# A change to a kernel

A Trainium2 kernel in Tile. Each change is traced through the code before it is run; then its result is given, and at the end why.

## The inputs

From the reference program:

~~~python
D_MODEL = 1024
BATCH = 1
SEQ = 512
DEPTH = 2
GRID_W = 64
CTX_LEN = 256
N_MOD = 6
N_BRANCH = 3
NORM_EPS = 1e-6
RNN_WIDTH = D_MODEL
RNN_BLOCKS = 16
RNN_BLOCK = RNN_WIDTH // RNN_BLOCKS
RNN_CONV = 4
RNN_PAD = (2, 1)
RNN_C = 8.0
ATTN_HEADS = 8
HEAD_DIM = 64
ATTN_WIDTH = ATTN_HEADS * 2 * HEAD_DIM
ROPE_PAIRS_AXIS = HEAD_DIM // 4
ROPE_BASE = 10000.0
Q_BLOCK = 128
CONV_WIDTH = D_MODEL
CONV_K = 31
CONV_PAD = ((CONV_K - 1) // 2, (CONV_K - 1) // 2)
D_FF = -(-8 * D_MODEL // (3 * 256)) * 256
OFF_RX = 0
OFF_K = OFF_RX + RNN_WIDTH
OFF_V = OFF_K + ATTN_WIDTH
CTX_COLS = OFF_V + ATTN_WIDTH
OFF_RG = CTX_COLS
OFF_Q = OFF_RG + RNN_WIDTH
OFF_CV = OFF_Q + ATTN_WIDTH
OFF_CG = OFF_CV + CONV_WIDTH
OFF_G = OFF_CG + CONV_WIDTH
IN_COLS = OFF_G + N_BRANCH * D_MODEL
kernel_name = 'hybrid_rglru_diffattn_conformer_dit'
~~~

The reference program's inputs, by name, type and shape:

~~~text
x: float32 [1, 512, 1024]
c: float32 [1, 1024]
ctx: float32 [1, 256, 1024]
c_ctx: float32 [1024]
w_mod: float32 [2, 1024, 6144]
b_mod: float32 [2, 6144]
g_norm1: float32 [2, 1024]
g_norm2: float32 [2, 1024]
w_in: float32 [2, 1024, 10240]
b_in: float32 [2, 10240]
rnn_conv_w: float32 [2, 4, 1024]
rnn_conv_b: float32 [2, 1024]
rnn_w_a: float32 [2, 2, 16, 64, 64]
rnn_b_a: float32 [2, 2, 1024]
rnn_w_x: float32 [2, 2, 16, 64, 64]
rnn_b_x: float32 [2, 2, 1024]
rnn_lambda: float32 [2, 2, 1024]
w_rnn_o: float32 [2, 1024, 1024]
lambda_qk: float32 [2, 4, 64]
g_subln: float32 [2, 128]
w_attn_o: float32 [2, 1024, 1024]
conv_dw_w: float32 [2, 31, 1024]
conv_dw_b: float32 [2, 1024]
conv_ln_g: float32 [2, 1024]
conv_ln_b: float32 [2, 1024]
w_conv_o: float32 [2, 1024, 1024]
w_out: float32 [2, 1024, 1024]
w_ffn_in: float32 [2, 1024, 5632]
w_ffn_out: float32 [2, 2816, 1024]
g_final: float32 [1024]
~~~

## The kernel

This version passes the check below.

~~~python
import math
from contextlib import ExitStack
import concourse.bass as bass
import concourse.tile as tile
from concourse import bass_utils, mybir
from concourse.masks import make_identity
from concourse._compat import with_exitstack
F32 = mybir.dt.float32
F32R = mybir.dt.float32r
AF = mybir.ActivationFunctionType
ALU = mybir.AluOpType
AX = mybir.AxisListType
PSUM = bass.MemoryType.PSUM
DRAM = bass.MemoryType.DRAM
P = 128
D = 1024
NB = D // P
S = 512
C = 256
TA = S + C
SEG = [(0, S), (S, C)]
DEPTH = 2
EPS = 1e-6
DFF = 2816
CK = 31
O_RX, O_K, O_V, O_RG, O_Q, O_CV, O_CG, O_G = [i * D for i in range(8)]
PG1, PG2, PBIN, PCB, PDB, PGF = 0, 8, 16, 96, 104, 112
PCW, PBA, PBX, PLM, PLG, PLB, PSL = 128, 160, 176, 192, 208, 216, 224
PDW, PBM = 256, 512
NP = 560
LEAD = 12
FILL = [[3, 3, 3, 3, 3, 3, 2, 2, 4, 2], [3, 3, 3, 3, 3, 3, 2, 2, 4, 2]]
FILL_RNN = [[0, 0, 0, 1, 1, 1, 1, 0], [0, 0, 0, 1, 1, 1, 1, 0]]
GELU = math.sqrt(2.0 / math.pi)
SH1, SC1, GA1, SH2, SC2, GA2 = range(6)
@with_exitstack
def kernel_body(ctx: ExitStack, tc: tile.TileContext, x, c, ctxt, c_ctx, w_mod, b_mod, g_norm1, g_norm2,
                       w_in, b_in, rnn_conv_w, rnn_conv_b, rnn_w_a, rnn_b_a, rnn_w_x, rnn_b_x, rnn_lambda, w_rnn_o,
                       lambda_qk, g_subln, w_attn_o, conv_dw_w, conv_dw_b, conv_ln_g, conv_ln_b, w_conv_o,
                       w_out, w_ffn_in, w_ffn_out, g_final, rope_c, rope_s, out, dbg=None):
    nc = tc.nc
    act, vec, pe, sy, gp = nc.scalar, nc.vector, nc.tensor, nc.sync, nc.gpsimd
    dbg = dbg or {}
    cp = ctx.enter_context(tc.tile_pool(name="cp", bufs=1))
    up = ctx.enter_context(tc.tile_pool(name="up", bufs=16))
    ap = ctx.enter_context(tc.tile_pool(name="ap", bufs=16))
    tp = ctx.enter_context(tc.tile_pool(name="tp", bufs=20))
    wp = ctx.enter_context(tc.tile_pool(name="wp", bufs=2))
    sp = ctx.enter_context(tc.tile_pool(name="sp", bufs=24))
    pp = ctx.enter_context(tc.tile_pool(name="pp", bufs=2, space=PSUM))
    dp = ctx.enter_context(tc.tile_pool(name="dp", bufs=1, space=DRAM))
    def ut():
        return up.tile([P, TA], F32R, tag="u", name="u")
    def at(dt=F32R):
        return ap.tile([P, TA], dt, tag="a", name="a")
    def tt(dt=F32):
        return tp.tile([P, 813], dt, tag="t", name="t")
    def ttr():
        return tt(F32R)
    def st(n=8):
        return sp.tile([P, 8], F32, tag="s", name="s")
    turn = [0]
    def sq():
        return pp.tile([P, 1024], F32, tag="sq", name="sq", bufs=2)
    def big():
        turn[0] = 0 if attn[0] else (turn[0] + 1) % 3
        return sq() if turn[0] else pp.tile([P, 1024], F32, tag="big", name="big", bufs=1)
    attn = [False]
    def small():
        return pp.tile([P, 512], F32, tag="small", name="small", bufs=2)
    def raw():
        return wp.tile([P, 1024], F32, tag="raw", name="raw", bufs=3)
    ident = cp.tile([P, P], F32, tag="ident", name="ident")
    make_identity(nc, ident)
    ones = cp.tile([P, P], F32, tag="ones", name="ones")
    gp.memset(ones, 1.0)
    meanv = cp.tile([P, 1], F32, tag="meanv", name="meanv")
    gp.memset(meanv, 1.0 / (32 * D))
    nmeanv = cp.tile([P, 1], F32, tag="nmeanv", name="nmeanv")
    gp.memset(nmeanv, -1.0 / (32 * D))
    epsv = cp.tile([P, 1], F32, tag="epsv", name="epsv")
    gp.memset(epsv, EPS)
    cosT = cp.tile([P, S], F32, tag="cosT", name="cosT")
    sinT = cp.tile([P, S], F32, tag="sinT", name="sinT")
    gws = [cp.tile([P, 4, P], F32, tag=f"gw{i}", name=f"gw{i}") for i in range(2)]
    for g in gws:
        gp.memset(g, 0.0)
    hres = [dp.tile([P, TA], F32, tag=f"hres{j}", name=f"hres{j}") for j in range(NB)]
    thg = [[dp.tile([P, TA], F32, tag=f"thg{r}_{j}", name=f"thg{r}_{j}") for j in range(NB)] for r in range(3)]
    vsp = [dp.tile([P, TA], F32, tag=f"vsp{j}", name=f"vsp{j}") for j in range(NB)]
    part = [dp.tile([P, TA], F32, tag=f"part{j}", name=f"part{j}") for j in range(NB)]
    sT = cp.tile([P, NB, 32], F32, tag="sT", name="sT")
    gp.memset(sT, 0.0)
    crow = raw()
    sy.dma_start(crow[0:8, 0:P], c.rearrange("o (b p) -> (o b) p", p=P))
    sy.dma_start(crow[8:16, 0:P], c_ctx.rearrange("(b p) -> b p", p=P))
    cps = small()
    pe.transpose(cps[:, 0:16], crow[0:16, 0:P], ident[0:16, 0:16])
    act.activation(sT[:, :, 0:2], cps[:, 0:16].rearrange("p (v b) -> p b v", v=2), AF.Silu)
    class L:
        pass
    def load_params(l):
        r = L()
        rt = raw()
        gp.memset(rt[:, 0:640], 0.0)
        def rows(g, r0, src, n):
            sy.dma_start(rt[r0:r0 + n, g * P:(g + 1) * P], src)
        def v1(a):
            return a.rearrange("(b p) -> b p", p=P)
        def v2(a):
            return a.rearrange("k (b p) -> (k b) p", p=P)
        rows(0, PG1, v1(g_norm1[l]), 8)
        rows(0, PG2, v1(g_norm2[l]), 8)
        rows(0, PBIN, v1(b_in[l]), 80)
        rows(0, PCB, v1(rnn_conv_b[l]), 8)
        rows(0, PDB, v1(conv_dw_b[l]), 8)
        rows(0, PGF, v1(g_final), 8)
        rows(1, PCW - P, v2(rnn_conv_w[l]), 32)
        rows(1, PBA - P, v2(rnn_b_a[l]), 16)
        rows(1, PBX - P, v2(rnn_b_x[l]), 16)
        rows(1, PLM - P, v2(rnn_lambda[l]), 16)
        rows(1, PLG - P, v1(conv_ln_g[l]), 8)
        rows(1, PLB - P, v1(conv_ln_b[l]), 8)
        rows(1, PSL - P, g_subln[l:l + 1], 1)
        dwr = v2(conv_dw_w[l])
        rows(2, 0, dwr[0:128], 128)
        rows(3, 0, dwr[128:248], 120)
        rows(4, 0, v1(b_mod[l]), 48)
        ps = big()
        for g in range(5):
            pe.transpose(ps[:, g * P:(g + 1) * P], rt[:, g * P:(g + 1) * P], ident)
        r.p = cp.tile([P, NP], F32, tag=f"par{l}", name=f"par{l}")
        vec.tensor_copy(r.p, ps[:, 0:NP])
        for c0, c1, f in ((PBIN + O_CG // P, PBIN + 80, 0.5), (PBA, PLM, 0.5), (PDW, PDW + 248, 0.5),
                          (PBIN + O_Q // P, PBIN + O_CV // P, 0.125)):
            vec.tensor_scalar_mul(r.p[:, c0:c1], r.p[:, c0:c1], f)
        lam_init = 0.8 - 0.6 * math.exp(-0.3 * l)
        r.sl = cp.tile([P, 1], F32, tag=f"sl{l}", name=f"sl{l}")
        vec.tensor_scalar_mul(r.sl, r.p[:, PSL:PSL + 1], 1.0 - lam_init)
        lm = r.p[:, PLM:PLM + 16]
        def t16(n):
            return cp.tile([P, 16], F32, tag=f"sf{n}", name=f"sf{n}")
        ab, w, z, z2, q = t16(0), t16(1), t16(2), t16(3), t16(4)
        act.activation(ab, lm, AF.Abs)
        act.activation(w, ab, AF.Exp, scale=-1.0)
        vec.tensor_scalar_add(z, w, 2.0)
        vec.reciprocal(z, z)
        vec.tensor_mul(z, z, w)
        vec.tensor_mul(z2, z, z)
        vec.tensor_scalar(q, z2, 1.0 / 17, 1.0 / 15, op0=ALU.mult, op1=ALU.add)
        for k in (13, 11, 9, 7, 5, 3):
            vec.tensor_mul(q, q, z2)
            vec.tensor_scalar_add(q, q, 1.0 / k)
        vec.tensor_mul(q, q, z2)
        vec.scalar_tensor_tensor(q, q, 1.0, z, op0=ALU.add, op1=ALU.mult)
        vec.tensor_scalar(w, lm, -1.0, 0.0, op0=ALU.mult, op1=ALU.max)
        vec.scalar_tensor_tensor(q, q, 2.0, w, op0=ALU.mult, op1=ALU.add)
        r.c2 = cp.tile([P, 16], F32, tag=f"c2{l}", name=f"c2{l}")
        r.c4 = cp.tile([P, 16], F32, tag=f"c4{l}", name=f"c4{l}")
        vec.tensor_scalar_mul(r.c2, q, -4.0)
        vec.tensor_scalar_mul(r.c4, q, -8.0)
        lq = raw()[:, 0:256]
        sy.dma_start(lq, lambda_qk[l:l + 1].rearrange("o a d -> o (a d)").to_broadcast([P, 256]))
        lpr = raw()[:, 0:P].rearrange("p (a d) -> p a d", a=2)
        l4 = lq.rearrange("p (a b d) -> p a b d", a=2, b=2)
        vec.tensor_mul(lpr, l4[:, :, 0, :], l4[:, :, 1, :])
        ls = st()
        vec.tensor_reduce(ls[:, 0:2], lpr, axis=AX.X, op=ALU.add)
        act.activation(ls[:, 0:2], ls[:, 0:2], AF.Exp)
        r.nl = cp.tile([P, 1], F32, tag=f"nl{l}", name=f"nl{l}")
        vec.tensor_sub(r.nl, ls[:, 1:2], ls[:, 0:1])
        vec.tensor_scalar_add(r.nl, r.nl, -lam_init)
        r.mod = cp.tile([P, 48, 2], F32, tag=f"mod{l}", name=f"mod{l}")
        r.A = [cp.tile([P, 8, 2], F32, tag=f"A{l}{i}", name=f"A{l}{i}") for i in range(2)]
        return r
    def mod_steps(l, r, ch):
        ps = small()
        for k in range(NB):
            rt = raw()
            sy.dma_start(rt, w_mod[l, k * P:(k + 1) * P, ch * D:(ch + 1) * D])
            for q in range(4):
                pe.matmul(ps[32 * q:32 * q + 32, 0:256], sT[:, k, :], rt[:, q * 256:(q + 1) * 256],
                          start=(k == 0), stop=(k == NB - 1))
            yield
        ev = tt()
        act.copy(ev[:, 0:256], ps[:, 0:256])
        ps2 = small()
        for h in range(2):
            pe.transpose(ps2[:, h * P:(h + 1) * P], ev[:, h * P:(h + 1) * P], ident)
        dst = r.mod[:, ch * 8:(ch + 1) * 8, :].rearrange("p (q h) v -> p h q v", h=2)
        src = ps2[:, 0:256].rearrange("p (h q r) -> p h q r", h=2, q=4)
        bm = r.p[:, PBM + ch * 8:PBM + (ch + 1) * 8].rearrange("p (q h) -> p h q", h=2)
        for v in range(2):
            vec.tensor_add(dst[:, :, :, v], src[:, :, :, v], bm)
        if ch in (SC1, SC2):
            i = 0 if ch == SC1 else 1
            g = r.p[:, (PG1, PG2)[i]:(PG1, PG2)[i] + 8]
            for v in range(2):
                vec.scalar_tensor_tensor(r.A[i][:, :, v], r.mod[:, ch * 8:(ch + 1) * 8, v], 1.0, g,
                                         op0=ALU.add, op1=ALU.mult)
    background = []
    def tick():
        while background:
            try:
                next(background[0])
                return
            except StopIteration:
                background.pop(0)
    def drain(g):
        while True:
            try:
                next(g)
            except StopIteration as e:
                return e.value
    def wload(w, r0, nk, c0):
        rt = raw()
        n = nk * P
        sy.dma_start(rt[:, 0:n].rearrange("p (k c) -> p k c", c=P),
                     w[r0:r0 + n, c0:c0 + P].rearrange("(k p) c -> p k c", p=P))
        return rt
    def wsplit(rt, nk, later=None):
        n = nk * P
        hi = wp.tile([P, 1024], F32R, tag="whi", name="whi")
        lo = wp.tile([P, 1024], F32R, tag="wlo", name="wlo")
        act.copy(hi[:, 0:n], rt[:, 0:n])
        if later is None:
            vec.tensor_sub(lo[:, 0:n], rt[:, 0:n], hi[:, 0:n].bitcast(F32))
        else:
            later.append(lambda: vec.tensor_sub(lo[:, 0:n], rt[:, 0:n], hi[:, 0:n].bitcast(F32)))
        return hi, lo
    def kstep(ps, x, hi, lo, k, nk, segs):
        ws = slice(k * P, (k + 1) * P)
        xh, xl = x
        for i, (a, b) in enumerate(((hi, xh), (hi, xl), (lo, xh))):
            for s0, n in segs:
                pe.matmul(ps[:, s0:s0 + n], a[:, ws], b[:, s0:s0 + n],
                          start=(k == 0 and i == 0), stop=(k == nk - 1 and i == 2))
    def gemm_steps(xs, w, r0, c0, segs):
        nk = len(xs)
        with tc.high_priority():
            hi, lo = wsplit(wload(w, r0, nk, c0), nk)
        ps = big()
        for k in range(nk):
            kstep(ps, xs[k], hi, lo, k, nk, segs)
            if k % 2 == 1 and k < nk - 1:
                yield 1
        tick()
        return ps
    def gemm(*args):
        return drain(gemm_steps(*args))
    def split(src, T, pool_tile, bias=0.0, scale=1.0):
        hi, lo = pool_tile(), pool_tile()
        if not isinstance(bias, float):
            act.activation(hi[:, 0:T], src, AF.Identity, bias=bias, scale=1.0)
            vec.scalar_tensor_tensor(lo[:, 0:T], src, bias, hi[:, 0:T].bitcast(F32), op0=ALU.add, op1=ALU.subtract)
        elif isinstance(scale, float) and scale == 1.0:
            act.copy(hi[:, 0:T], src)
            vec.tensor_sub(lo[:, 0:T], src, hi[:, 0:T].bitcast(F32))
        else:
            act.activation(hi[:, 0:T], src, AF.Identity, bias=0.0, scale=scale)
            vec.scalar_tensor_tensor(lo[:, 0:T], src, scale, hi[:, 0:T].bitcast(F32), op0=ALU.mult, op1=ALU.subtract)
        return hi, lo
    def colsum(fn, T, coef):
        segs = [s for s in SEG if s[0] < T]
        acc = big()
        for j in range(NB):
            b = fn(j)
            q = 32 * (j % 4)
            for s0, n in segs:
                pe.matmul(acc[q:q + 32, s0:s0 + n], ones[:, 0:32], b[:, s0:s0 + n], start=(j < 4), stop=(j >= 4))
        ev = tt()
        act.copy(ev[:, 0:T], acc[:, 0:T])
        ps = small()
        for b in range(T // P):
            pe.matmul(ps[:, b:b + 1], ev[:, b * P:(b + 1) * P], coef, start=True, stop=True)
        return ps[:, 0:T // P]
    def bcast(cols, T):
        ps = big()
        for b in range(T // P):
            dg = sp.tile([P, P], F32, tag="dg", name="dg", bufs=3)
            vec.tensor_scalar_mul(dg, ident, cols[:, b:b + 1])
            pe.matmul(ps[:, b * P:(b + 1) * P], ones, dg, start=True, stop=True)
        return ps
    def rstd_of(fn, T):
        ms = colsum(fn, T, meanv)
        n = T // P
        r = st()
        act.activation(r[:, 0:n], ms, AF.Sqrt, bias=epsv)
        r2 = st()
        vec.reciprocal(r2[:, 0:n], r[:, 0:n])
        return bcast(r2, T)
    def square(src, T):
        sq = tt()
        act.activation(sq[:, 0:T], src, AF.Square)
        return sq
    def norm_mod(h, T, r, i, segs):
        rs = rstd_of(lambda j: square(h[j][:, 0:T], T), T)
        sh = r.mod[:, (SH1, SH2)[i] * 8:(SH1, SH2)[i] * 8 + 8, :]
        us = []
        for j in range(NB):
            tmp = tt()
            hi, lo = ut(), ut()
            for v, (s0, n) in enumerate(segs):
                ss = slice(s0, s0 + n)
                vec.scalar_tensor_tensor(tmp[:, ss], h[j][:, ss], r.A[i][:, j, v:v + 1], rs[:, ss],
                                         op0=ALU.mult, op1=ALU.mult)
                act.activation(hi[:, ss], tmp[:, ss], AF.Identity, bias=sh[:, j, v:v + 1], scale=1.0)
                vec.scalar_tensor_tensor(lo[:, ss], tmp[:, ss], sh[:, j, v:v + 1], hi[:, ss].bitcast(F32),
                                         op0=ALU.add, op1=ALU.subtract)
            us.append((hi, lo))
        return us
    prm = [load_params(0)]
    h = [tt() for _ in range(NB)]
    for tb in range(6):
        xr = raw()
        sy.dma_start(xr, x[0, tb * P:(tb + 1) * P, :] if tb < 4 else ctxt[0, (tb - 4) * P:(tb - 3) * P, :])
        pst = big()
        for j in range(NB):
            pe.transpose(pst[:, j * P:(j + 1) * P], xr[:, j * P:(j + 1) * P], ident)
        for j in range(NB):
            if j < 4:
                act.copy(h[j][:, tb * P:(tb + 1) * P], pst[:, j * P:(j + 1) * P])
            else:
                vec.tensor_copy(h[j][:, tb * P:(tb + 1) * P], pst[:, j * P:(j + 1) * P])
    for j in range(NB):
        sy.dma_start(hres[j], h[j][:, 0:TA])
    drain(mod_steps(0, prm[0], 0))
    drain(mod_steps(0, prm[0], 1))
    sy.dma_start(cosT, rope_c)
    sy.dma_start(sinT, rope_s)
    for l in range(DEPTH):
        r = prm[l]
        co = l < DEPTH - 1
        T = TA if co else S
        segs = SEG if co else SEG[:1]
        def pb(off, b):
            i = PBIN + off // P + b
            return r.p[:, i:i + 1]
        def dump(name, ts, n):
            if name in dbg and l == dbg["l"]:
                for j, t in enumerate(ts):
                    o = t
                    if isinstance(t, tuple):
                        o = tt()
                        vec.tensor_add(o[:, 0:n], t[0][:, 0:n].bitcast(F32), t[1][:, 0:n].bitcast(F32))
                    sy.dma_start(dbg[name][j * P:(j + 1) * P, 0:n], o[:, 0:n])
        u = norm_mod(h, TA, r, 0, SEG)
        dump("u", u, TA)
        def gate_block(br, b):
            g = gemm(u, w_in[l], 0, O_G + br * D + b * P, segs)
            gs = tt()
            act.activation(gs[:, 0:T], g[:, 0:T], AF.Tanh, bias=pb(O_G + br * D, b), scale=0.5)
            sy.dma_start(thg[br][b][:, 0:T], gs[:, 0:T])
        def value_block(hd):
            v = gemm(u, w_in[l], 0, O_V + hd * P, SEG)
            vs = tt()
            act.activation(vs[:, 0:TA], v[:, 0:TA], AF.Identity, bias=pb(O_V, hd), scale=1.0)
            vt = big()
            for kb in range(6):
                pe.transpose(vt[:, kb * P:(kb + 1) * P], vs[:, kb * P:(kb + 1) * P], ident)
            vtm = tt()
            act.copy(vtm[:, 0:TA], vt[:, 0:TA])
            sy.dma_start(vsp[hd], vtm[:, 0:TA])
        fill = []
        for b in range(NB):
            fill += [(value_block, b), (gate_block, 2, b), (gate_block, 0, b)]
        fill += [(gate_block, 1, b) for b in range(NB)]
        def filler(q, n=1):
            for _ in range(n):
                if q:
                    f = q.pop(0)
                    f[0](*f[1:])
        if l == 0:
            background.extend(mod_steps(0, r, ch) for ch in (GA1, SH2, SC2, GA2))
        z = []
        for b in range(NB):
            cv = gemm(u, w_in[l], 0, O_CV + b * P, segs)
            cg = gemm(u, w_in[l], 0, O_CG + b * P, segs)
            cvs, th, zp = tt(), tt(), tt()
            act.activation(cvs[:, 0:T], cv[:, 0:T], AF.Identity, bias=pb(O_CV, b), scale=1.0)
            act.activation(th[:, 0:T], cg[:, 0:T], AF.Tanh, bias=pb(O_CG, b), scale=0.5)
            gp.memset(zp[:, 0:15], 0.0)
            gp.memset(zp[:, 527:542], 0.0)
            if co:
                gp.memset(zp[:, 798:813], 0.0)
            for s0, n in segs:
                d0 = 15 if s0 == 0 else 542
                vec.scalar_tensor_tensor(zp[:, d0:d0 + n], th[:, s0:s0 + n], 1.0, cvs[:, s0:s0 + n],
                                         op0=ALU.add, op1=ALU.mult)
            W = 783 if co else 512
            acc = tt()
            vec.tensor_scalar(acc[:, 0:W], zp[:, 0:W], r.p[:, PDW + b:PDW + b + 1], r.p[:, PDB + b:PDB + b + 1],
                              op0=ALU.mult, op1=ALU.add)
            for k in range(1, CK - 1):
                i = PDW + k * 8 + b
                vec.scalar_tensor_tensor(acc[:, 0:W], zp[:, k:k + W], r.p[:, i:i + 1], acc[:, 0:W],
                                         op0=ALU.mult, op1=ALU.add)
            k = CK - 1
            i = PDW + k * 8 + b
            zc = at(F32)
            for s0, n in segs:
                d0 = 0 if s0 == 0 else 527
                vec.scalar_tensor_tensor(zc[:, s0:s0 + n], zp[:, d0 + k:d0 + k + n], r.p[:, i:i + 1],
                                         acc[:, d0:d0 + n], op0=ALU.mult, op1=ALU.add)
            z.append(zc)
            filler(fill, FILL[l][b])
        ac, ar, aa, ms, held = [], [], [], [], []
        early, late, heads, todo = [], [], {}, []
        nq = T // P
        def wide():
            return pp.tile([P, 1024], F32, tag="big", name="big", bufs=1)
        def norm_lane():
            n = T // P
            acc, ev, mc, rs = [], [], st(), st()
            def add(j, src):
                q = 32 * (j % 4)
                if j == 0:
                    acc.append(wide())
                for s0, w in segs:
                    pe.matmul(acc[-1][q:q + 32, s0:s0 + w], ones[:, 0:32], src[:, s0:s0 + w],
                              start=(j < 4), stop=(j >= 4))
            def evac():
                ev.append(tt())
                act.copy(ev[-1][:, 0:T], acc[-1][:, 0:T])
            def turn(coef):
                acc.append(small())
                for b in range(n):
                    pe.matmul(acc[-1][:, b:b + 1], ev[-1][:, b * P:(b + 1) * P], coef, start=True, stop=True)
            def mean():
                act.copy(mc[:, 0:n], acc[-1][:, 0:n])
            def spread(cols):
                acc.append(wide())
                for b in range(n):
                    dg = sp.tile([P, P], F32, tag="dg", name="dg", bufs=3)
                    vec.tensor_scalar_mul(dg, ident, cols[:, b:b + 1])
                    pe.matmul(acc[-1][:, b * P:(b + 1) * P], ones, dg, start=True, stop=True)
            sqs = {}
            def center(j):
                vec.tensor_add(z[j][:, 0:T], z[j][:, 0:T], acc[-1][:, 0:T])
            def square_(j):
                sqs[j] = tt()
                act.activation(sqs[j][:, 0:T], z[j][:, 0:T], AF.Square)
            def root():
                act.activation(rs[:, 0:n], acc[-1][:, 0:n], AF.Sqrt, bias=epsv)
                vec.reciprocal(rs[:, 0:n], rs[:, 0:n])
            n1 = {}
            def silu(j):
                n1[j] = tt()
                vec.tensor_mul(n1[j][:, 0:T], z[j][:, 0:T], acc[-1][:, 0:T])
                act.activation(n1[j][:, 0:T], n1[j][:, 0:T], AF.Silu, bias=r.p[:, PLB + j:PLB + j + 1],
                               scale=r.p[:, PLG + j:PLG + j + 1])
            def parts(j):
                ac.append(split(n1.pop(j)[:, 0:T], T, at))
            head = [lambda j=j: add(j, z[j]) for j in range(NB - 1)]
            tail = [lambda: add(NB - 1, z[NB - 1]), None, evac, None, lambda: turn(nmeanv), None, mean, None,
                    lambda: spread(mc), None]
            tail += [lambda j=j: center(j) for j in range(NB)]
            for j in range(NB + 2):
                if j < NB:
                    tail.append(lambda j=j: square_(j))
                if j > 1:
                    tail.append(lambda j=j: add(j - 2, sqs.pop(j - 2)))
            tail += [None, evac, None, lambda: turn(meanv), None, root, None, None, None, lambda: spread(rs), None]
            for j in range(NB):
                tail += [lambda j=j: silu(j), lambda j=j: parts(j)]
            return head, tail
        class Block:
            pass
        blocks = {}
        def rx_job(b):
            k = blocks[b] = Block()
            k.gw = gws[b % 2]
            def start():
                for g, wsrc in ((0, rnn_w_a), (2, rnn_w_x)):
                    for e in range(2):
                        sy.dma_start(k.gw[64 * e:64 * e + 64, g:g + 2, 64 * e:64 * e + 64],
                                     wsrc[l, :, 2 * b + e].rearrange("d i o -> i d o"))
            def cw(i):
                return r.p[:, PCW + i * 8 + b:PCW + i * 8 + b + 1]
            def done(rx):
                xp = k.xp = tt()
                gp.memset(xp[:, 0:2], 0.0)
                gp.memset(xp[:, 514:516], 0.0)
                gp.memset(xp[:, 772:773], 0.0)
                act.activation(xp[:, 2:514], rx[:, 0:S], AF.Identity, bias=pb(O_RX, b), scale=1.0)
                act.activation(xp[:, 516:772], rx[:, S:TA], AF.Identity, bias=pb(O_RX, b), scale=1.0)
            def one():
                k.a0 = tt()
                vec.tensor_scalar(k.a0[:, 0:770], k.xp[:, 0:770], cw(0), r.p[:, PCB + b:PCB + b + 1],
                                  op0=ALU.mult, op1=ALU.add)
            def tap(i):
                vec.scalar_tensor_tensor(k.a0[:, 0:770], k.xp[:, i:770 + i], cw(i), k.a0[:, 0:770],
                                         op0=ALU.mult, op1=ALU.add)
            def last(s0, n):
                if s0 == 0:
                    k.xr = tt()
                d0 = 0 if s0 == 0 else 514
                vec.scalar_tensor_tensor(k.xr[:, s0:s0 + n], k.xp[:, d0 + 3:d0 + 3 + n], cw(3), k.a0[:, d0:d0 + n],
                                         op0=ALU.mult, op1=ALU.add)
                if s0:
                    del k.a0, k.xp
            def after(rx):
                done(rx)
                early.extend([one, lambda: tap(1), lambda: tap(2), lambda: last(*SEG[0]), lambda: last(*SEG[1])])
            return u, w_in[l], 0, O_RX + b * P, SEG, start, after
        def rg_job(b):
            k = blocks[b]
            def done(rg):
                k.ge = tt()
                act.activation(k.ge[:, 0:T], rg[:, 0:T], AF.Identity, bias=pb(O_RG, b), scale=1.0)
                early.extend([g1, g2, g3, g4, g5])
                late.extend(late_steps(b))
            def g1():
                k.gx = tt()
                vec.tensor_mul(k.gx[:, 0:T], k.ge[:, 0:T], k.ge[:, 0:T])
            def g2():
                vec.tensor_scalar(k.gx[:, 0:T], k.gx[:, 0:T], GELU * 0.044715, GELU, op0=ALU.mult, op1=ALU.add)
            def g3():
                vec.tensor_mul(k.gx[:, 0:T], k.gx[:, 0:T], k.ge[:, 0:T])
            def g4():
                act.activation(k.gx[:, 0:T], k.gx[:, 0:T], AF.Tanh)
            def g5():
                vec.scalar_tensor_tensor(k.ge[:, 0:T], k.gx[:, 0:T], 1.0, k.ge[:, 0:T], op0=ALU.add, op1=ALU.mult)
                del k.gx
            return u, w_in[l], 0, O_RG + b * P, segs, None, done
        def late_steps(b):
            k = blocks[b]
            k.th, k.ti, k.al, k.tl = [None] * 2, [None] * 2, [None] * 2, [None] * 2
            A = slice(0, TA)
            def gate(g):
                k.ps = wide()
                for s0, n in SEG:
                    pe.matmul(k.ps[:, s0:s0 + n], k.gw[:, g, :], k.xr[:, s0:s0 + n], start=True, stop=True)
            def bend(to, d, base):
                to[d] = tt()
                hb = r.p[:, base + d * 8 + b:base + d * 8 + b + 1]
                act.activation(to[d][:, A], k.ps[:, A], AF.Tanh, bias=hb, scale=0.5)
                del k.ps
            def t_log(d):
                c2 = r.c2[:, d * 8 + b:d * 8 + b + 1]
                k.tl[d] = tt()
                act.activation(k.tl[d][:, A], k.th[d][:, A], AF.Tanh, bias=c2, scale=c2)
            def decay(d):
                c2 = r.c2[:, d * 8 + b:d * 8 + b + 1]
                k.al[d] = tt()
                act.activation(k.al[d][:, A], k.th[d][:, A], AF.Exp, bias=c2, scale=c2)
            def decay2(d):
                c4 = r.c4[:, d * 8 + b:d * 8 + b + 1]
                act.activation(k.th[d][:, A], k.th[d][:, A], AF.Exp, bias=c4, scale=c4)
            def t_in(d):
                vec.scalar_tensor_tensor(k.ti[d][:, A], k.ti[d][:, A], 1.0, k.xr[:, A], op0=ALU.add, op1=ALU.mult)
                if d:
                    del k.xr
            def expm1(d):
                vec.scalar_tensor_tensor(k.tl[d][:, A], k.th[d][:, A], 1.0, k.tl[d][:, A], op0=ALU.add, op1=ALU.mult)
                k.th[d] = None
            def root(d):
                act.activation(k.tl[d][:, A], k.tl[d][:, A], AF.Sqrt, scale=-0.25)
            def b_in_(d):
                vec.tensor_mul(k.ti[d][:, A], k.ti[d][:, A], k.tl[d][:, A])
            def scan(d, ctx_part):
                hh, al, ti = k.tl[d], k.al[d], k.ti[d]
                s0, n = SEG[1 if ctx_part else 0]
                sl = slice(s0, s0 + n)
                if d == 0:
                    init = 0.0 if ctx_part else hh[:, TA - 1:TA]
                    vec.tensor_tensor_scan(hh[:, sl], al[:, sl], ti[:, sl], init, op0=ALU.mult, op1=ALU.add)
                else:
                    init = 0.0 if ctx_part else hh[:, S:S + 1]
                    vec.tensor_tensor_scan(hh[:, sl][:, ::-1], al[:, sl][:, ::-1], ti[:, sl][:, ::-1], init,
                                           op0=ALU.mult, op1=ALU.add)
                if not ctx_part:
                    k.al[d] = k.ti[d] = None
            def join():
                vec.tensor_add(k.tl[0][:, 0:T], k.tl[0][:, 0:T], k.tl[1][:, 0:T])
                k.tl[1] = None
            def gated():
                o = k.tl[0]
                vec.scalar_tensor_tensor(o[:, 0:T], o[:, 0:T], 0.5, k.ge[:, 0:T], op0=ALU.mult, op1=ALU.mult)
                del k.ge
            def out():
                if b < 2:
                    held.append(k)
                else:
                    parts(k)
            res = []
            for d in range(2):
                res += [lambda d=d: gate(d), lambda d=d: bend(k.th, d, PBA), None,
                        lambda d=d: gate(2 + d), lambda d=d: bend(k.ti, d, PBX),
                        lambda d=d: t_log(d), lambda d=d: decay(d), lambda d=d: decay2(d),
                        lambda d=d: t_in(d), lambda d=d: expm1(d)]
            res += [lambda: root(0), lambda: root(1)]
            for d in range(2):
                res += [lambda d=d: b_in_(d), lambda d=d: scan(d, True), lambda d=d: scan(d, False)]
            return res + [join, gated, out]
        def parts(k):
            ar.append(split(k.tl[0][:, 0:T], T, at))
            k.tl[0] = None
        def c_job(b):
            ld = []
            def start():
                ld.append(tt())
                sy.dma_start(ld[0][:, 0:T], thg[2][b][:, 0:T])
            def done(ps):
                g = ld.pop()
                vec.scalar_tensor_tensor(g[:, 0:T], g[:, 0:T], 1.0, ps[:, 0:T], op0=ALU.add, op1=ALU.mult)
                sy.dma_start(part[b][:, 0:T], g[:, 0:T])
                if b == NB - 1:
                    while held:
                        parts(held.pop(0))
            return ac, w_conv_o[l], 0, b * P, segs, start, done
        def r_job(b):
            ld = []
            def start():
                for src in (thg[0][b], part[b]):
                    t = tt()
                    sy.dma_start(t[:, 0:T], src[:, 0:T])
                    ld.append(t)
            def done(ps):
                g, pr = ld
                vec.scalar_tensor_tensor(g[:, 0:T], g[:, 0:T], 1.0, ps[:, 0:T], op0=ALU.add, op1=ALU.mult)
                vec.tensor_add(g[:, 0:T], g[:, 0:T], pr[:, 0:T])
                sy.dma_start(part[b][:, 0:T], g[:, 0:T])
                ld.clear()
            return ar, w_rnn_o[l], 0, b * P, segs, start, done
        def gate_job(br, b):
            def done(ps):
                gs = tt()
                act.activation(gs[:, 0:T], ps[:, 0:T], AF.Tanh, bias=pb(O_G + br * D, b), scale=0.5)
                sy.dma_start(thg[br][b][:, 0:T], gs[:, 0:T])
            return u, w_in[l], 0, O_G + br * D + b * P, segs, None, done
        def value_job(hd):
            def done(v):
                vs = tt()
                act.activation(vs[:, 0:TA], v[:, 0:TA], AF.Identity, bias=pb(O_V, hd), scale=1.0)
                def turn():
                    vt = wide()
                    for kb in range(6):
                        pe.transpose(vt[:, kb * P:(kb + 1) * P], vs[:, kb * P:(kb + 1) * P], ident)
                    vtm = tt()
                    act.copy(vtm[:, 0:TA], vt[:, 0:TA])
                    sy.dma_start(vsp[hd], vtm[:, 0:TA])
                early.extend([None, None, turn])
            return u, w_in[l], 0, O_V + hd * P, SEG, None, done
        def fill_jobs(n):
            res = []
            for _ in range(min(n, len(fill))):
                f = fill.pop(0)
                res.append(value_job(f[1]) if f[0] is value_block else gate_job(*f[1:]))
            return res
        def flush(n):
            stage = None
            while todo and n > 0 and stage in (None, todo[0][1]):
                _, stage, f = todo.pop(0)
                f()
                n -= 1
        def rope_split(hd, t, n):
            sw, hi, lo = tt(), ttr(), ttr()
            def swap(q):
                act.copy(sw[32 * q:32 * q + 32, 0:S], t[32 * (q ^ 1):32 * (q ^ 1) + 32, 0:S])
            todo.extend((hd, s, f) for s, f in [
                (0, lambda: swap(0)), (0, lambda: swap(1)), (0, lambda: swap(2)), (0, lambda: swap(3)),
                (1, lambda: vec.tensor_mul(t[:, 0:S], t[:, 0:S], cosT)),
                (1, lambda: vec.tensor_mul(sw[:, 0:S], sw[:, 0:S], sinT)),
                (1, lambda: vec.tensor_add(t[:, 0:S], t[:, 0:S], sw[:, 0:S])),
                (2, lambda: act.copy(hi[:, 0:n], t[:, 0:n])),
                (3, lambda: vec.tensor_sub(lo[:, 0:n], t[:, 0:n], hi[:, 0:n].bitcast(F32)))])
            return hi, lo
        def q_job(hd):
            def done(ps):
                qs = tt()
                act.activation(qs[:, 0:T], ps[:, 0:T], AF.Identity, bias=pb(O_Q, hd), scale=0.125)
                heads[hd] = [rope_split(hd, qs, T)]
            return u, w_in[l], 0, O_Q + hd * P, segs, None, done
        def k_job(hd):
            def done(ps):
                ks = tt()
                act.activation(ks[:, 0:TA], ps[:, 0:TA], AF.Identity, bias=pb(O_K, hd), scale=1.0)
                heads[hd].append(rope_split(hd, ks, TA))
            return u, w_in[l], 0, O_K + hd * P, SEG, None, done
        def product_stream(jobs):
            raws, ws = {}, {}
            def load(i):
                if i < len(jobs) and i not in raws:
                    raws[i] = wload(*jobs[i][1:2], jobs[i][2], NB, jobs[i][3])
            def prep(i):
                if i < len(jobs) and i not in ws:
                    load(i)
                    ws[i] = wsplit(raws[i], NB, los)
            los = []
            prep(0)
            los.pop()()
            load(1)
            load(2)
            for i, (xs, w, r0, c0, sg, start, done) in enumerate(jobs):
                if i in marks:
                    marks[i]()
                if start:
                    start()
                hi, lo = ws[i]
                ps = big() if i >= first else sq()
                nk = NB
                for k in range(nk):
                    while len(xs) <= k:
                        pop(norm or late)
                    kstep(ps, xs[k], hi, lo, k, nk, sg)
                    if k == 2:
                        prep(i + 1)
                        load(i + 3)
                    if k == 4 and los:
                        los.pop()()
                    if k == nk - 1:
                        done(ps)
                    yield 1
        def scores(hd, qt):
            qhl, khl = heads[hd][0:2]
            ksegs = SEG if qt < 4 else SEG[1:]
            k0 = ksegs[0][0]
            kw = TA - k0
            sps = [sq(), sq()]
            qsl = slice(qt * P, (qt + 1) * P)
            for s0, n in ksegs:
                for i, (qq, kk) in enumerate(((0, 0), (0, 1), (1, 0))):
                    for m in range(2):
                        mr = slice(64 * m, 64 * m + 64)
                        pe.matmul(sps[m][:, s0:s0 + n], qhl[qq][mr, qsl], khl[kk][mr, s0:s0 + n],
                                  start=(i == 0), stop=(i == 2))
            mx, sm, f = st(), st(), st()
            es = [tt(), tt()]
            def expo(m):
                act.activation(es[m][:, 0:kw], sps[m][:, k0:TA], AF.Exp, bias=mx[:, m:m + 1],
                               accum_out=sm[:, m:m + 1])
            def combine():
                vec.reciprocal(f[:, 0:2], sm[:, 0:2])
                vec.scalar_tensor_tensor(f[:, 2:3], f[:, 1:2], sm[:, 0:1], r.nl, op0=ALU.mult, op1=ALU.mult)
                vec.scalar_tensor_tensor(es[0][:, 0:kw], es[1][:, 0:kw], f[:, 2:3], es[0][:, 0:kw],
                                         op0=ALU.mult, op1=ALU.add)
            for m in range(2):
                vec.tensor_reduce(mx[:, m:m + 1], sps[m][:, k0:TA], axis=AX.X, op=ALU.max, negate=True)
            expo(0)
            return es[0], f, kw, lambda: expo(1), combine
        def turn_weights(w, kw, between):
            wt = tt()
            for g0 in range(0, kw, S):
                n = min(S, kw - g0)
                tps = small()
                for i in range(0, n, P):
                    pe.transpose(tps[:, i:i + P], w[:, g0 + i:g0 + i + P], ident)
                act.copy(wt[:, g0:g0 + n], tps[:, 0:n])
                if g0 == 0:
                    between()
            return wt
        def mix(hd, qt, wt, f, kw):
            vtm, osb, ssq = heads[hd][2:5]
            nk = kw // P
            ops = small()
            for i in range(nk):
                vb = 6 - nk + i
                pe.matmul(ops[:, 0:P], wt[:, i * P:(i + 1) * P], vtm[:, vb * P:(vb + 1) * P],
                          start=(i == 0), stop=(i == nk - 1))
            oq = osb[:, qt * P:(qt + 1) * P]
            vec.tensor_scalar_mul(oq, ops[:, 0:P], f[:, 0:1])
            jk = sp.tile([P, P], F32, tag="dg", name="jk", bufs=3)
            act.activation(jk, oq, AF.Square, accum_out=ssq[:, qt:qt + 1])
        def head_norm(hd):
            osb, ssq = heads[hd][3:5]
            ms2, rr, t1 = st(), st(), st()
            ss = slice(0, nq)
            def one():
                vec.tensor_scalar(ms2[:, ss], ssq[:, ss], 1.0 / P, EPS, op0=ALU.mult, op1=ALU.add)
            def two():
                act.activation(rr[:, ss], ms2[:, ss], AF.Ln)
                act.activation(rr[:, ss], rr[:, ss], AF.Exp, scale=-0.5)
            def three():
                vec.tensor_mul(t1[:, ss], rr[:, ss], rr[:, ss])
                vec.scalar_tensor_tensor(t1[:, ss], t1[:, ss], -0.5, ms2[:, ss], op0=ALU.mult, op1=ALU.mult)
                vec.scalar_tensor_tensor(rr[:, ss], t1[:, ss], 1.5, rr[:, ss], op0=ALU.add, op1=ALU.mult)
                for qt in range(nq):
                    oq = osb[:, qt * P:(qt + 1) * P]
                    gp.tensor_scalar_mul(oq, oq, rr[:, qt:qt + 1])
            return [one, two, three, lambda: head_out(hd)]
        def head_out(hd):
            osb = heads[hd][3]
            hi, lo = at(), at()
            for g0, gn in ((0, 4), (4, 2)):
                if g0 >= nq:
                    break
                ot = small()
                for i in range(gn):
                    pe.transpose(ot[:, i * P:(i + 1) * P], osb[:, (g0 + i) * P:(g0 + i + 1) * P], ident)
                sl = slice(g0 * P, (g0 + gn) * P)
                act.activation(hi[:, sl], ot[:, 0:gn * P], AF.Identity, bias=0.0, scale=r.sl)
                vec.scalar_tensor_tensor(lo[:, sl], ot[:, 0:gn * P], r.sl, hi[:, sl].bitcast(F32),
                                         op0=ALU.mult, op1=ALU.subtract)
            aa.append((hi, lo))
        tiles = [(hd, qt) for hd in range(NB) for qt in range(nq)]
        n_conv, n_norm = FILL[l][NB:]
        jobs, marks, due_late = fill_jobs(n_conv), {}, []
        with_norm = len(jobs)
        jobs += [rx_job(0), rg_job(0)] + fill_jobs(n_norm) + [rx_job(1), rg_job(1)]
        due_late.append(len(jobs))
        jobs += [c_job(b) for b in range(NB)]
        due_late.append(len(jobs))
        for b in range(2, NB):
            jobs += [rx_job(b), rg_job(b)]
            due_late.append(len(jobs))
            jobs += fill_jobs(FILL_RNN[l][b])
        jobs += [q_job(0), k_job(0)]
        first = len(jobs)
        due_late.append(first)
        jobs += [r_job(b) for b in range(NB)]
        for hd in range(1, NB):
            jobs += [q_job(hd), k_job(hd)]
        jobs += fill_jobs(len(fill))
        n_steps = 8 * len(jobs)
        due, at_step = [], 8.0 * first
        for hd, qt in tiles:
            share = 16 / nq if co is False else (1.75 if qt < 4 else 4.5)
            if hd == 0:
                share *= 5
            due.append((at_step + 0.3 * share + LEAD, at_step + share + LEAD))
            at_step += share
        due.append((n_steps, n_steps))
        side = product_stream(jobs)
        done_steps = 0
        def fill_to(n):
            nonlocal done_steps
            while done_steps + 0.5 < n and next(side, None) is not None:
                done_steps += 1
        def nothing():
            pass
        def pop(lane):
            f = lane.pop(0)
            if f is not None:
                f()
        with tc.manual_schedule(engines={mybir.EngineType.PE, mybir.EngineType.Activation, mybir.EngineType.DVE}):
            norm_head, norm = norm_lane()
            while norm_head:
                pop(norm_head)
            while done_steps < 8 * first:
                fill_to(done_steps + 1)
                if early:
                    pop(early)
                if done_steps > 8 * with_norm and norm:
                    pop(norm)
                elif late and done_steps > 8 * with_norm:
                    end = min(8 * d for d in due_late + [n_steps] if 8 * d > done_steps)
                    for _ in range(-(-len(late) // (end - done_steps))):
                        pop(late)
                flush(1)
            while early:
                pop(early)
            while late:
                pop(late)
            dump("zc", ac, T)
            dump("ar", ar, T)
            attn[0] = True
            fill_to(8 * first + LEAD)
            while todo:
                flush(9)
            before, after = None, []
            for i, it in enumerate(tiles + [None]):
                cur, expo1, combine = None, nothing, nothing
                if it is not None:
                    hd, qt = it
                    if qt == 0:
                        while len(heads.get(hd, ())) < 2:
                            fill_to(done_steps + 1)
                        while todo and todo[0][0] <= hd:
                            flush(1)
                        vtm = tt()
                        sy.dma_start(vtm[:, 0:TA], vsp[hd])
                        heads[hd] += [vtm, tt(), st()]
                    if i in (0, 1):
                        act.preload_act_table_set("natural_log_exp_and_others")
                    w, f, kw, expo1, combine = scores(hd, qt)
                    cur = (it, w, f, kw)
                    flush(2)
                fill_to(due[i][0])
                if before is None:
                    expo1()
                    combine()
                else:
                    (bh, bq), w, f, kw = before
                    wt = turn_weights(w, kw, expo1)
                    combine()
                    if after:
                        after.pop(0)()
                    flush(2)
                    fill_to(due[i][1])
                    mix(bh, bq, wt, f, kw)
                    if after:
                        after.pop(0)()
                    if bq == nq - 1:
                        after = head_norm(bh)
                        after.pop(0)()
                    flush(2)
                before = cur
            fill_to(n_steps)
            while todo:
                flush(9)
            while after:
                after.pop(0)()
        attn[0] = False
        dump("aa", aa, T)
        def project_steps(ys, w, br, stage):
            for b in range(NB):
                g = tt()
                sy.dma_start(g[:, 0:T], thg[br][b][:, 0:T])
                if stage > 0:
                    pr = tt()
                    sy.dma_start(pr[:, 0:T], part[b][:, 0:T])
                ps = yield from gemm_steps(ys, w, 0, b * P, segs)
                o = g
                vec.scalar_tensor_tensor(o[:, 0:T], g[:, 0:T], 1.0, ps[:, 0:T], op0=ALU.add, op1=ALU.mult)
                if stage > 0:
                    vec.tensor_add(o[:, 0:T], o[:, 0:T], pr[:, 0:T])
                if stage < 2:
                    sy.dma_start(part[b][:, 0:T], o[:, 0:T])
                else:
                    ms.append(split(o[:, 0:T], T, ut, scale=0.5))
                yield 1
        drain(project_steps(aa, w_attn_o[l], 1, 2))
        def resid(dst, ps, old, ga, j):
            for v, (s0, n) in enumerate(segs):
                ss = slice(s0, s0 + n)
                vec.scalar_tensor_tensor(dst[:, ss], ps[:, ss], r.mod[:, ga * 8 + j, v:v + 1], old[:, ss],
                                         op0=ALU.mult, op1=ALU.add)
        h = []
        for j in range(NB):
            hj = tt()
            sy.dma_start(hj[:, 0:T], hres[j][:, 0:T])
            ps = gemm(ms, w_out[l], 0, j * P, segs)
            resid(hj, ps, hj, GA1, j)
            h.append(hj)
        dump("h1", h, T)
        u = norm_mod(h, T, r, 1, segs)
        parts = [(0, 8), (8, 7), (15, 7)]
        if l == 0:
            prm.append(load_params(1))
            background.extend(mod_steps(1, prm[1], ch) for ch in range(6))
        def ffn_in(f):
            g = gemm(u, w_ffn_in[l], 0, f * P, segs)
            p = gemm(u, w_ffn_in[l], 0, DFF + f * P, segs)
            s = tt()
            act.activation(s[:, 0:T], g[:, 0:T], AF.Silu)
            vec.tensor_mul(s[:, 0:T], p[:, 0:T], s[:, 0:T])
            return s
        pend = []
        for pi, (f0, fn) in enumerate(parts):
            fs = [split(s[:, 0:T], T, at) for s in pend]
            for f in range(f0 + len(pend), f0 + fn):
                fs.append(split(ffn_in(f)[:, 0:T], T, at))
            pend = [ffn_in(f0 + fn)] if pi < 2 else []
            for j in range(NB):
                ps = gemm(fs, w_ffn_out[l], f0 * P, j * P, segs)
                resid(h[j], ps, h[j], GA2, j)
                if co and pi == 2:
                    sy.dma_start(hres[j][:, 0:T], h[j][:, 0:T])
        while background:
            tick()
        dump("h2", h, T)
    rs = rstd_of(lambda j: square(h[j][:, 0:S], S), S)
    for j in range(NB):
        y = tt()
        vec.scalar_tensor_tensor(y[:, 0:S], h[j][:, 0:S], prm[0].p[:, PGF + j:PGF + j + 1], rs[:, 0:S],
                                 op0=ALU.mult, op1=ALU.mult)
        ps = small()
        for tb in range(4):
            pe.transpose(ps[:, tb * P:(tb + 1) * P], y[:, tb * P:(tb + 1) * P], ident)
        o = tt()
        act.copy(o[:, 0:S], ps[:, 0:S])
        sy.dma_start(out[0, :, j * P:(j + 1) * P].rearrange("(b p) c -> p b c", p=P),
                     o[:, 0:S].rearrange("p (b c) -> p b c", c=P))
_INS = ['x', 'c', 'ctx', 'c_ctx', 'w_mod', 'b_mod', 'g_norm1', 'g_norm2', 'w_in', 'b_in', 'rnn_conv_w', 'rnn_conv_b',
        'rnn_w_a', 'rnn_b_a', 'rnn_w_x', 'rnn_b_x', 'rnn_lambda', 'w_rnn_o', 'lambda_qk', 'g_subln', 'w_attn_o',
        'conv_dw_w', 'conv_dw_b', 'conv_ln_g', 'conv_ln_b', 'w_conv_o', 'w_out', 'w_ffn_in', 'w_ffn_out', 'g_final']
_OUTS = [((1, S, D), 'float32')]
def rope_tables():
    import numpy as np
    f = np.float32
    r = np.repeat(np.arange(S // 64, dtype=f), 64)
    col = np.tile(np.arange(64, dtype=f), S // 64)
    inv = np.power(f(10000.0), -np.arange(16, dtype=f) / f(16)).astype(f)
    ang = np.concatenate([r[:, None] * inv, col[:, None] * inv], axis=-1)
    cs, sn = np.cos(ang).astype(f).T, np.sin(ang).astype(f).T
    return (np.ascontiguousarray(np.concatenate([cs] * 4)), np.ascontiguousarray(np.concatenate([-sn, sn, -sn, sn])))
def kernel(**inputs):
    import numpy as _np
    import concourse.bacc as _bacc
    import concourse.tile as _tile
    from concourse import mybir as _mybir
    from concourse.bass_utils import run_bass_kernel_spmd as _run
    nc = _bacc.Bacc("TRN2", target_bir_lowering=False, num_devices=1)
    arrays, args = {}, []
    consts = dict(zip(('rope_c', 'rope_s'), rope_tables()))
    for name in _INS + ['rope_c', 'rope_s']:
        a = _np.ascontiguousarray(consts[name] if name in consts else inputs[name])
        arrays[f"in_{name}_dram"] = a
        args.append(nc.dram_tensor(f"in_{name}_dram", a.shape, _mybir.dt.from_np(a.dtype), kind="ExternalInput").ap())
    for i, (shape, dtype) in enumerate(_OUTS):
        dt = _mybir.dt.from_np(_np.dtype(dtype))
        args.append(nc.dram_tensor(f"out_{i}_dram", shape, dt, kind="ExternalOutput").ap())
    with _tile.TileContext(nc, schedule_with_timeline_sim=True) as tc:
        kernel_body(tc, *args)
    r = _run(nc, [arrays], core_ids=[0])
    got = tuple(r.results[0][f"out_{i}_dram"] for i in range(len(_OUTS)))
    return got[0]
~~~

## The check

Each version is built for the chip and then run in the instruction-level simulator with its race detector on. The run must end, and the outputs must be finite and agree with the reference within bounds. A version can fail by a data race, a semaphore race, a deadlock, NaN or inf, wrong values, a read of memory that it has not written, or a refusal by the build. The simulator fills memory that was never written with NaN and refuses most reads of bytes that still belong to an earlier tile. Tile gives a tile its slot at its first write; tiles of one tag take their slots in the order in which the code first writes them, while other ready work may be reordered; a deadlock over slots is found when the kernel is built.

## Change 1, to the kernel above

~~~diff
--- before.py
+++ after.py
@@ -29,7 +29,7 @@
 PDW, PBM = 256, 512
 NP = 560
 LEAD = 12
-FILL = [[3, 3, 3, 3, 3, 3, 2, 2, 4, 2], [3, 3, 3, 3, 3, 3, 2, 2, 4, 2]]
+FILL = [[3, 3, 3, 3, 2, 2, 2, 2, 3, 5], [3, 3, 3, 3, 2, 2, 2, 2, 3, 5]]
 FILL_RNN = [[0, 0, 0, 1, 1, 1, 1, 0], [0, 0, 0, 1, 1, 1, 1, 0]]
 GELU = math.sqrt(2.0 / math.pi)
 SH1, SC1, GA1, SH2, SC2, GA2 = range(6)
@@ -405,7 +405,7 @@
             z.append(zc)
             filler(fill, FILL[l][b])
         ac, ar, aa, ms, held = [], [], [], [], []
-        early, late, heads, todo = [], [], {}, []
+        early, late, heads, todo, c_done = [], [], {}, [], [0]
         nq = T // P
         def wide():
             return pp.tile([P, 1024], F32, tag="big", name="big", bufs=1)
@@ -444,9 +444,10 @@
                 act.activation(rs[:, 0:n], acc[-1][:, 0:n], AF.Sqrt, bias=epsv)
                 vec.reciprocal(rs[:, 0:n], rs[:, 0:n])
             n1 = {}
-            def silu(j):
+            def scaled(j):
                 n1[j] = tt()
                 vec.tensor_mul(n1[j][:, 0:T], z[j][:, 0:T], acc[-1][:, 0:T])
+            def silu(j):
                 act.activation(n1[j][:, 0:T], n1[j][:, 0:T], AF.Silu, bias=r.p[:, PLB + j:PLB + j + 1],
                                scale=r.p[:, PLG + j:PLG + j + 1])
             def parts(j):
@@ -461,8 +462,13 @@
                 if j > 1:
                     tail.append(lambda j=j: add(j - 2, sqs.pop(j - 2)))
             tail += [None, evac, None, lambda: turn(meanv), None, root, None, None, None, lambda: spread(rs), None]
-            for j in range(NB):
-                tail += [lambda j=j: silu(j), lambda j=j: parts(j)]
+            for j in range(NB + 2):
+                if j < NB:
+                    tail.append(lambda j=j: scaled(j))
+                if 0 < j <= NB:
+                    tail.append(lambda j=j: silu(j - 1))
+                if j > 1:
+                    tail.append(lambda j=j: parts(j - 2))
             return head, tail
         class Block:
             pass
@@ -578,11 +584,10 @@
                 o = k.tl[0]
                 vec.scalar_tensor_tensor(o[:, 0:T], o[:, 0:T], 0.5, k.ge[:, 0:T], op0=ALU.mult, op1=ALU.mult)
                 del k.ge
-            def out():
-                if b < 2:
+                if c_done[0] < NB:
                     held.append(k)
                 else:
-                    parts(k)
+                    early.extend([None, None, None, lambda: parts(k)])
             res = []
             for d in range(2):
                 res += [lambda d=d: gate(d), lambda d=d: bend(k.th, d, PBA), None,
@@ -592,7 +597,7 @@
             res += [lambda: root(0), lambda: root(1)]
             for d in range(2):
                 res += [lambda d=d: b_in_(d), lambda d=d: scan(d, True), lambda d=d: scan(d, False)]
-            return res + [join, gated, out]
+            return res + [join, gated]
         def parts(k):
             ar.append(split(k.tl[0][:, 0:T], T, at))
             k.tl[0] = None
@@ -605,7 +610,8 @@
                 g = ld.pop()
                 vec.scalar_tensor_tensor(g[:, 0:T], g[:, 0:T], 1.0, ps[:, 0:T], op0=ALU.add, op1=ALU.mult)
                 sy.dma_start(part[b][:, 0:T], g[:, 0:T])
-                if b == NB - 1:
+                c_done[0] += 1
+                if c_done[0] == NB:
                     while held:
                         parts(held.pop(0))
             return ac, w_conv_o[l], 0, b * P, segs, start, done
@@ -634,11 +640,12 @@
                 vs = tt()
                 act.activation(vs[:, 0:TA], v[:, 0:TA], AF.Identity, bias=pb(O_V, hd), scale=1.0)
                 def turn():
-                    vt = wide()
-                    for kb in range(6):
-                        pe.transpose(vt[:, kb * P:(kb + 1) * P], vs[:, kb * P:(kb + 1) * P], ident)
                     vtm = tt()
-                    act.copy(vtm[:, 0:TA], vt[:, 0:TA])
+                    for s0, n in SEG:
+                        vt = small()
+                        for i in range(0, n, P):
+                            pe.transpose(vt[:, i:i + P], vs[:, s0 + i:s0 + i + P], ident)
+                        act.copy(vtm[:, s0:s0 + n], vt[:, 0:n])
                     sy.dma_start(vsp[hd], vtm[:, 0:TA])
                 early.extend([None, None, turn])
             return u, w_in[l], 0, O_V + hd * P, SEG, None, done
~~~

### Trace

1. Hunks in order.
 - `FILL`: both layers go from conv counts 3,3,3,3,3,3,2,2 and 4,2 to 3,3,3,3,2,2,2,2 and 3,5. This moves entries of `fill` between `filler` and job lists.
 - `c_done = [0]`: a Python counter, made new per layer.
 - `silu` is split into `scaled` (tag "t" tile, VectorE multiply with PSUM) and `silu` (ScalarE, in place).
 - The tail loop runs `NB + 2` trips, three stages deep; it touches tags "t" and "a".
 - `out` is removed; `gated` now chooses `held` or `early`.
 - `return res + [join, gated]`: 30 steps.
 - `c_job.done` counts to NB before flushing `held`.
 - `value_job.turn`: one "big" tile becomes two "small" tiles.

2. Does `FILL` still consume all 32 entries? The conv loop now takes 20, `n_conv` 3, `n_norm` 5, `FILL_RNN` 4: total 32. The old sum was 22+4+2+4 = 32. Entries 0..19 end at value 6 and gate 2 of block 6. The three conv jobs are gate 0 block 6, value 7 and gate 2 block 7. The norm jobs are gate 0 block 7 and gate 1 blocks 0..3; the last four gate 1 blocks follow. Every `thg` and `vsp` tile is still written, and its reader is a `c_job`, an `r_job`, `project_steps` or the `vtm` load, all later in the code. Closed.

3. Fewer `gemm` calls mean fewer `tick` calls. Is `background` left half done with a "small" tile held across the manual region? In layer 0 four generators give 8 yields each, and a finished one falls through to the next in the same tick, so 33 ticks finish them. The conv loop gives 16 + 20 = 36. Closed by that count.

4. `value_job` now runs for head 7 as job 1. Its `done` runs when `done_steps` becomes 16, and `early.extend([None, None, turn])` is popped at 16, 17 and 18. At that point the norm head has issued `add(0)` to `add(6)` into a `wide()` tile, whose `evac` comes only after step 24. A "big" request here would wait on a later instruction, but the new code asks for `small()`. Who else holds "small" then? The norm lane's `turn(nmeanv)` is after step 24, and `mod_steps` is finished. Two slots suffice for trips (0,512) and (512,256).

5. Operands of that turn: `vt[:, i:i + P]` with i = 0,128,256,384 and then 0,128; `vs[:, s0 + i:...]` reaches 512+128+128 = 768. Each tile is one 2 KiB bank. Both `act.copy` calls cover exactly the columns transposed, and together fill `vtm[:, 0:768]`, which the DMA reads. Transposes accumulate nothing across calls. Bank sharing between TensorE and ScalarE goes through Tile's tracked dependencies, and the second trip has another tile. Closed.

6. Norm tail length: 10 + 8 + 16 + 11 + 24 = 69. Norm pops start at `done_steps` 25 (with_norm = 3), one per step, and end at 93. The first `c_job` has index 3+2+5+2 = 12, step 96. So `ac` is complete before it, and `pop(norm or late)` is not forced there.

7. Pipelined stages. Trip 0: `scaled(0)`. Trip 1: `scaled(1)`, `silu(0)`. Trip 2: `scaled(2)`, `silu(1)`, `parts(0)`. Trip 8: `silu(7)`, `parts(6)`. Trip 9: `parts(7)`. `n1[j]` is written by `scaled` before `silu` reads it and popped in `parts`. `acc[-1]` stays the `spread(rs)` tile, since nothing appends after it. `ac` is appended in order 0..7.

8. Slots of tag "a" (16): z holds 8. At `parts(j)` z up to j+2 has had its last read, so for j = 0 the total is 5+2, for j = 5 it is 0+12, for j = 7 it is 16. Never above 16 and every release precedes in code order. Tag "t": three `n1` tiles plus block 0's `xr`, `ge`, a few early tiles and a gate tile, well under 20.

9. Late steps of block 0: `rg_job(0)` ends at 40, but `norm` has priority until 93. At 94 the end is 96, so 15 pops at 94 and 15 at 95. These use `wide()`; the last norm reader of "big", `scaled(7)`, is already issued. "t" tiles: at most tl, al, ti of d=0, th, ti, tl, al of d=1, xr, ge, and block 1's xr: about 10. `gws[0]` is rewritten by `rx_job(2)` only from step 160, after these reads, and Tile tracks it. No cycle.

10. `held`: block 0 reaches `gated` at 95 with `c_done` 0. Block 1's 30 steps start at 96, one per step, ending at 125, with `c_done` 3. Both are held. At step 160 `c_job(7)` calls `done` after its last `kstep`; `c_done[0] == NB`, so blocks 0 and 1 are split after every reader of `ac` is issued. Tag "a" then frees in order.

11. Blocks 2..7: is `ar` kept in block order, and is `parts` always popped? Block 2's late steps run 176..191; `gated` at 191 appends three None and the lambda, behind step 191's early pop. At 192 g1..g5 of block 3 follow, so `parts` runs at 195 and g5 at 200. Block 3's `gated` comes near 215, after its `ge` is done. FIFO keeps the order.

12. Suspicion: does block 7's `parts` miss the drain, as `while early` stands before `while late`? Then an `r_job` would call `pop(norm or late)` on an empty list. Late gets 30 steps at 8X, with 16 steps to 8*first. Two pops each for 14 steps leave 2, then 1 and 1: `gated` at 8*first-1. The next trip pops one None and the loop ends. `while early: pop(early)` then runs `parts(7)`, with `late` already empty. Closed.

13. The lambda's name `parts`: the function is defined before use in each layer, and the list `parts = [(0, 8), ...]` is bound only after the manual region; layer 1 redefines the function first. `k` is local to its `late_steps`. The longer life of `k.tl[0]` adds one "t" tile: beside q and k rope tiles (up to 8) and block 7's last tiles, still under 20.

14. Weighing: no fault was found on any traced path. The riskiest new access is the delayed split of block 7 before the first `r_job` matmul on it, closed by `while early: pop(early)` after a late lane that empties one step before the end. Next is the value turn, closed by its use of `small()`. The forecast is a pass.

Verdict before the run: it passes the check (chance of passing: 92 in 100).

### Result

The version passed the check.

## Why change 1 passed

A near version deadlocked:

~~~text
DeadlockException: Deadlock detected!
Tile raw_3534 (needed by I-3535, InstDMACopy from kernel.py::218) is waiting for a slot of tag 'raw' (without tag= or offset=, a tile's tag is its name) of pool 'wp' (bufs=3); all of that tag's slots are held by raw_3345, raw_3403, raw_3470.
Tile big_3451 (needed by I-3452, InstMatmult from kernel.py::645) is waiting for a slot of tag 'big' (without tag= or offset=, a tile's tag is its name) of pool 'pp' (bufs=1); all of that tag's slots are held by big_3298.
If the tiles on a line above must be live at the same time, raise bufs= for their tag or give some of them another tag.
[cut]
~~~

From that version to this one:

~~~diff
--- before.py
+++ after.py
@@ -641,9 +641,10 @@
                 act.activation(vs[:, 0:TA], v[:, 0:TA], AF.Identity, bias=pb(O_V, hd), scale=1.0)
                 def turn():
-                    vt = wide()
-                    for kb in range(6):
-                        pe.transpose(vt[:, kb * P:(kb + 1) * P], vs[:, kb * P:(kb + 1) * P], ident)
                     vtm = tt()
-                    act.copy(vtm[:, 0:TA], vt[:, 0:TA])
+                    for s0, n in SEG:
+                        vt = small()
+                        for i in range(0, n, P):
+                            pe.transpose(vt[:, i:i + P], vs[:, s0 + i:s0 + i + P], ident)
+                        act.copy(vtm[:, s0:s0 + n], vt[:, 0:n])
                     sy.dma_start(vsp[hd], vtm[:, 0:TA])
                 early.extend([None, None, turn])
~~~

The likeliest place to break is the new `value_job`. The conv counts now sum to 20, so entry 21 of `fill`, value 7, becomes job 1 of `product_stream`. Its `turn` is popped at step 18.

By then `norm_head` has accumulated seven of eight blocks into the only "big" slot (`bufs=1`). `add(NB - 1, z[NB - 1])` and `evac`, which would free it, are popped only from step 25, when `done_steps > 8 * with_norm`.

The near version called `vt = wide()` there. Its message says a `big` tile needed by an `InstMatmult` waits while `big_3298` holds all the slots; likely these are the turn's transpose and the norm accumulator. TensorE is under `manual_schedule`, so the last add and the copy that follows it stand behind the transpose that waits for them. The rule, from the code and the message: a tile may not wait for a slot whose release needs an instruction issued later on the same manual queue. The `raw` line is likely the loads blocked behind it.

`vt = small()` has two slots, and nothing else holds them then: `mod_steps` is done and `turn(nmeanv)` comes later. In the kernel before the change, conv counts summing to 22 ran value 7 in `filler`, so no `value_job` existed.

The trace in hindsight. The forecast was right. Step 4 decided it: it placed the turn at step 18, against an `evac` after step 24, and said that a "big" request there would wait on a later instruction. That is the near version's deadlock. The recount agrees: 33 ticks against 36, a norm tail of 69 ending at step 93, the first `c_job` from step 96, 30 late steps, and `gated` at 95, 125, 191 and 8*first-1. Step 14 ranked the block 7 split above the turn; the near run shows that the turn was the live danger. The pass settles the slot totals of tags "t" and "a", which steps 8, 9 and 13 estimated in part. What the kernel does on a chip was not run.

To carry over. When a change of fill counts moves a job into a manually scheduled stream, check at which step its PSUM tile is first written, and whether a single-slot tag is then held by an accumulation whose last matmul and evacuation are issued later.
